# A change to a kernel

A Trainium2 kernel in raw Bass for eight cores. Each change is traced through the code before it is run; then its result is given, and at the end why.

## The inputs

From the reference program:

~~~python
D_MODEL = 1024
BATCH = 4
SEQ = 4096
DEPTH = 2
PLE_DIM = 256
POOL_WINDOWS = (2, 4, 8, 16)
N_POOL_GROUPS = 4
POOL_WIDTH = D_MODEL
POOL_GROUP_DIM = POOL_WIDTH // N_POOL_GROUPS
SGU_WIDTH = D_MODEL
SGU_CHUNK = 128
SGU_GROUPS = 8
SGU_GROUP_DIM = SGU_WIDTH // SGU_GROUPS
N_BRANCH = 2
IN_WIDTH = POOL_WIDTH + 2 * SGU_WIDTH + N_BRANCH * D_MODEL
D_FF = 4 * D_MODEL
EPS = 1e-6
kernel_name = "hybrid_pool_sgu_gated_block"
def setup_inputs(seed: int = 0) -> dict:
    key = jax.random.key(seed)
    ks = jax.random.split(key, 24)
    def nrm(k, shape, scale):
        return jax.random.normal(k, shape, jnp.float32) * scale
    def gain(k, shape):
        return 1.0 + 0.05 * jax.random.normal(k, shape, jnp.float32)
    L, D = DEPTH, D_MODEL
    return {
        "x": nrm(ks[0], (BATCH, SEQ, D), 1.0),
        "p": nrm(ks[1], (DEPTH, BATCH, SEQ, PLE_DIM), 1.0),
        "pre_mix_g": gain(ks[2], (L, D)),
        "w_in": nrm(ks[3], (L, D, IN_WIDTH), D ** -0.5),
        "b_in": nrm(ks[4], (L, IN_WIDTH), 0.02),
        "pool_w": nrm(ks[5], (L, N_POOL_GROUPS, POOL_GROUP_DIM, POOL_GROUP_DIM), POOL_GROUP_DIM ** -0.5),
        "pool_scale": gain(ks[6], (L, POOL_WIDTH)),
        "sgu_ln_g": gain(ks[7], (L, SGU_WIDTH)),
        "sgu_ln_b": nrm(ks[8], (L, SGU_WIDTH), 0.02),
        "sgu_w_s": nrm(ks[9], (L, SGU_GROUPS, SGU_CHUNK, SGU_CHUNK), SGU_CHUNK ** -0.5),
        "sgu_b_s": 1.0 + 0.1 * jax.random.normal(ks[10], (L, SGU_GROUPS, SGU_CHUNK), jnp.float32),
        "w_pa": nrm(ks[11], (L, POOL_WIDTH, D), POOL_WIDTH ** -0.5),
        "w_pb": nrm(ks[12], (L, SGU_WIDTH, D), SGU_WIDTH ** -0.5),
        "w_o": nrm(ks[13], (L, D, D), D ** -0.5),
        "post_mix_g": gain(ks[14], (L, D)),
        "pre_ffn_g": gain(ks[15], (L, D)),
        "w_ff1": nrm(ks[16], (L, D, D_FF), D ** -0.5),
        "w_ff2": nrm(ks[17], (L, D_FF, D), D_FF ** -0.5),
        "post_ffn_g": gain(ks[18], (L, D)),
        "w_ple_gate": nrm(ks[19], (L, D, D), D ** -0.5),
        "w_ple_proj": nrm(ks[20], (L, PLE_DIM, D), PLE_DIM ** -0.5),
        "post_ple_g": gain(ks[21], (L, D)),
    }
~~~

## The kernel

This version passes the check below. Parts that the changes do not touch are left out, as marked.

~~~python
import numpy as np
import concourse.bass as bass
import concourse.mybir as mybir
from contextlib import ExitStack
from concourse.bass_utils import run_bass_kernel_spmd
F32 = mybir.dt.float32
BF16 = mybir.dt.bfloat16
AF = mybir.ActivationFunctionType
ALU = mybir.AluOpType
D = 1024
L = 2
NCORES = 8
OWN = 2048
HALO = 128
NTOK = OWN + HALO
TT = 512
NTILE = 4
OWN0 = 32
COLS = OWN0 + TT
EPS = 1e-6
NBLK = 36
NCONST = L * 96 + 128 + 80
NWBUF = 4
BLK = 4096
SHORT_POOLW, SHORT_PROJ = 10, 34
V_PREMIX, V_POSTMIX, V_PREFFN, V_POSTFFN, V_POSTPLE, V_PSCALE, V_LNG, V_LNB = range(8)
# ... lines 27 to 33 left out
NS_COL = 0.417
# ... lines 35 to 40 left out
class Op:
    __slots__ = ("i", "eng", "fns", "ns", "deps", "sem", "inc", "table", "nominal", "late", "tok", "users",
                 "left", "ready", "end", "due")
    def __init__(self, i, eng, fns, ns, deps, sem, inc, table, nominal, late):
        self.i, self.eng, self.fns, self.ns, self.deps = i, eng, fns, ns, deps
# ... lines 46 to 52 left out
class Prog:
    ENG = ("pe", "act", "dve", "pool", "sp")
# ... lines 55 to 61 left out
    def add_sem(self, key, handle):
        self.semh[key] = handle
    def _record(self, eng, fns, ns, reads, writes, sem, inc, table=None, late=0.0):
# ... lines 65 to 72 left out
        op = Op(len(self.ops), eng, fns, ns, deps, sem, inc, table, self.clock, late)
# ... lines 74 to 83 left out
    def op(self, eng, ns, fn, reads=(), writes=(), table=None, late=0.0):
        return self._record(eng, [fn], ns, reads, writes, eng, 1, table, late)
    def group(self, fns, ns, reads=(), writes=()):
        return self._record("pe", fns, ns, reads, writes, "pe", 1)
    def dma(self, eng, sem, fn, ns, reads=(), writes=()):
        return self._record(eng, [fn], ns, reads, writes, sem, 16)
# ... lines 90 to 107 left out
    def _backward(self):
# ... lines 109 to 119 left out
        while n:
            best = None
            for k in self.ENG:
                if k in self.FREE:
                    ps = pools[k]
# ... lines 125 to 173 left out
    def _forward(self):
# ... lines 175 to 191 left out
        while left:
            best = None
            for k in self.ENG:
                if k in self.FREE:
                    ps = pools[k]
# ... lines 197 to 199 left out
                    pick, key = None, None
                    for o in ps:
# ... lines 202 to 206 left out
                        if key is None or (x, o.i) < key:
                            pick, key = o, (x, o.i)
# ... lines 209 to 253 left out
    def build(self, final_eng, final):
# ... lines 255 to 260 left out
        for k in self.ENG:
            seen = {}
            q = self.q[k]
            for o in order[k]:
# ... lines 265 to 267 left out
                q.append(lambda e, fn=o.fns[-1], s=s, n=o.inc: fn(e).then_inc(s, n))
            if k == final_eng:
                self._waits(k, final, seen, q)
    def _waits(self, k, deps, seen, q):
        need = {}
        for d in deps:
            key, val = d.tok
# ... lines 275 to 278 left out
            if need.get(key, 0) < val:
                need[key] = val
        for key, val in need.items():
            seen[key] = val
            s = self.semh[key]
            q.append(lambda e, s=s, val=val: e.wait_ge(s, val))
def R(n, const=False):
    return [Res(const) for _ in range(n)]
def act_ns(n, psum, ptrs=0):
    return (136.0 if psum else 190.0) + 0.833 * n + 93.0 * ptrs
def dve_ns(n, psum, rate=1.0):
    return (115.0 if psum else 185.0) + 1.042 * n / rate
def build_nc():
    nc = bass.Bass("TRN2", target_bir_lowering=False)
    xT = nc.dram_tensor("xT", [128, 8, NTOK], F32, kind="ExternalInput").ap()
    pT = nc.dram_tensor("pT", [L, 128, 2, NTOK], F32, kind="ExternalInput").ap()
    wst = nc.dram_tensor("wst", [L, NBLK, 128, BLK], F32, kind="ExternalInput").ap()
    cpack_d = nc.dram_tensor("cpack", [128, NCONST], F32, kind="ExternalInput").ap()
    bvrow_d = nc.dram_tensor("bvrow", [2, L * 1024], F32, kind="ExternalInput").ap()
# ... lines 298 to 303 stand in the diff
            return es.enter_context(nc.sbuf_tensor(name, shape, dt))
        WB = sb("WB", [128, NWBUF, BLK], BF16)
        BF = sb("BF", [128, 1024], F32)
        WSB = sb("WSB", [128, 1024], BF16)
        VB2 = sb("VB2", [2, L * 1024], BF16)
        CPACK = sb("CPACK", [128, NCONST], F32)
        CV = CPACK[:, 0:L * 64]
        BIN = CPACK[:, L * 64:L * 96]
        CM = CPACK[:, L * 96:L * 96 + 128]
        PC = CPACK[:, L * 96 + 128:NCONST]
        ONEB = sb("ONEB", [128, 128], BF16)
# ... lines 315 to 317 left out
        TMP = sb("TMP", [128, 3, 528], F32)
        S1 = sb("S1", [128, COLS], F32)
        S2 = sb("S2", [128, COLS], F32)
        ZH = sb("ZH", [128, L, 8, 16], F32)
        T16 = sb("T16", [128, 16], F32)
        ST = sb("ST", [128, 2, 2, 6], F32)
        MVA = sb("MVA", [128, 2, 5, 2], F32)
# ... lines 325 to 331 stand in the diff
        rZH = [R(8) for _ in range(L)]
        rC, rOne = Res(), Res()
        rRSTD, rNMR = Res(), Res()
        class Stream:
            def __init__(self, s):
                self.s = s
                n = "AB"[s]
                self.xoff = 16 if s == 0 else 32
                self.X = sb("X" + n, [128, 8, COLS - self.xoff], F32)
                self.rX = R(8)
                self.off, self.U, self.rU, self.cb = [], [], [], []
                for i in range(7):
                    off = (0 if i in (0, 6) else 16) if s == 0 else 32
                    self.off.append(off)
                    self.rU.append(R(8))
                    self.cb.append((COLS - off) * 2)
                both = sb("U56" + n, [128, 8 * (2 * COLS - self.off[5] - self.off[6])], BF16)
                w5 = 8 * (COLS - self.off[5])
# ... lines 350 to 363 left out
                for key in ("x", "o", "p", "e0", "e1"):
                    P.add_sem(key + n, es.enter_context(nc.semaphore("s_" + key + n)))
            def u(self, i, c, a, b):
                w = COLS - self.off[i]
                o = self.off[i]
                return self.U[i][:, c * w + a - o: c * w + b - o]
# ... lines 370 to 385 left out
            def x(self, c, a, b):
                return self.X[:, c, a - self.xoff: b - self.xoff]
            def rb(self, a, b):
                return self.RB[:, a - self.xoff: b - self.xoff]
        SA, SB = Stream(0), Stream(1)
# ... lines 391 to 394 left out
        psn = [0]
        def banks(n):
            b = psn[0]
            if b + n > 8:
                b = 0
            psn[0] = (b + n) % 8
            return list(range(b, b + n))
# ... lines 402 to 406 left out
        def blocks(a, b):
            n = b - a
            if n <= 512:
                return [(a, n)]
            h = n // 2
            return [(a, h), (a + h, h)]
        def ps(bks, cbl):
            w = cbl[0][1]
            if len(bks) == 1:
                return PS[:, bks[0], 0:w]
# ... lines 417 to 431 stand in the diff
        def w_take(n):
            i = wstate["cons"]
            wstate["cons"] += n
            return [(i + j) % NWBUF for j in range(n)]
        def cv(l, vi, c):
            col = (l * 8 + vi) * 8 + c
            return CV[:, col:col + 1]
        def load_first():
            for d in range(4):
                P.dma("sp" if d % 2 == 0 else "act", "f%d" % d, lambda e, d=d: e.dma_start(
                    out=SA.X[:, 2 * d:2 * d + 2, :], in_=xT[:, 2 * d:2 * d + 2, HALO - 16:HALO + TT]), 2000.0,
                    writes=SA.rX[2 * d:2 * d + 2])
                if d == 0:
                    P.dma("act", "cst", lambda e: e.dma_start(out=CPACK[:], in_=cpack_d), 700.0, writes=[rC])
# ... lines 446 to 448 left out
            w_issue(SA.rX)
# ... lines 450 to 452 left out
        def load_x(S, t):
            a = OWN0 if t else 16
            c0 = HALO + t * TT - (OWN0 - a)
# ... lines 456 to 465 left out
        rC.const = rOne.const = True
# ... lines 467 to 472 left out
        NTH = SA.flat(1, 4224, 1024, BF16)
        rNTH = SA.rr(1, 4224, 6272)
        VTH = SA.flat(4, 4224, 1024)
        rVTH = SA.rr(4, 4224, 8320)
        def load_x_early(S, t):
            c0 = HALO + t * TT
# ... lines 479 to 497 left out
        def sgu_setup2(l):
            wsf, rwsf = rw[0]
            for hh in range(2):
                bk = banks(1)
                P.group([lambda e, bk=bk, hh=hh: e.matmul(
                    PS[:, bk[0], :], ONEF[:], wsf[:, hh * 512:(hh + 1) * 512], start=True, stop=True)],
                    4 * 512 * NS_COL, reads=[rOne] + rwsf, writes=[rPS[bk[0]]])
                for h4 in range(4):
                    h = hh * 4 + h4
                    sl = slice(h * 128, (h + 1) * 128)
                    P.op("dve", dve_ns(128, True), lambda e, bk=bk, h4=h4, sl=sl, h=h: e.scalar_tensor_tensor(
                        out=BF[:, sl], in0=PS[:, bk[0], h4 * 128:(h4 + 1) * 128], scalar=cv(l, V_LNB, h),
                        in1=BF[:, sl], op0=ALU.mult, op1=ALU.add),
                        reads=[rPS[bk[0]], rC, rBF], writes=[rBF])
        def bias_setup():
            v = SB.flat(2, 0, 2048)[0:2, :]
            vh = SB.flat(3, 0, 2048, BF16)[0:2, :]
            vf = SB.flat(4, 0, 2048)[0:2, :]
            r2, r3, r4 = SB.rU[2], SB.rU[3], SB.rU[4]
            P.dma("sp", "bv", lambda e: e.dma_start(out=v, in_=bvrow_d), 300.0, writes=r2)
            P.op("dve", 1200.0, lambda e: e.tensor_copy(out=vh, in_=v), reads=r2, writes=r3)
            P.op("dve", 1200.0, lambda e: e.tensor_copy(out=vf, in_=vh), reads=r3, writes=r4)
            P.op("dve", 2300.0, lambda e: e.scalar_tensor_tensor(
# ... lines 521 to 531 stand in the diff
        def rsqrt_of(dst, rdst, bks, cbl):
            n = sum(w for _, w in cbl)
            P.op("act", act_ns(n, True, 1), lambda e: e.activation(
                out=sv(dst, cbl), in_=ps(bks, cbl), func=AF.Ln, bias=EPSC[:, 0:1], scale=1.0 / D),
                reads=[rPS[bk] for bk in bks] + [rOne], writes=[rdst], table="ln")
            P.op("act", act_ns(n, False), lambda e: e.activation(out=dst, in_=dst, func=AF.Exp, scale=-0.5),
                 reads=[rdst], writes=[rdst], table="ln")
        class Pass:
            def __init__(self, S, st, l):
                self.S, self.l = S, l
                self.t = 2 * st + S.s
                self.halo = self.t == 0
                self.zr = ((0 if l == 0 else 16) if self.halo else OWN0, COLS)
                self.r = (16 if (self.halo and l == 0) else OWN0, COLS)
                self.cbs = blocks(*self.r)
                self.zcbs = blocks(*self.zr)
                self.n = self.r[1] - self.r[0]
                self.early = st > 0 and l == 0
                self.last = l == L - 1
            def sq(self, dc, a, b):
# ... lines 552 to 557 stand in the diff
                return self.S.x(dc, a, b), [self.S.rX[dc]]
            def premix_squares(self):
                a, b = (16, COLS) if self.halo else (OWN0, COLS)
                for dc in range(8):
                    xi, rx = self.xin(dc, a, b)
                    P.op("act", act_ns(b - a, False), lambda e, dc=dc, xi=xi: e.activation(
                        out=self.sq(dc, a, b), in_=xi, func=AF.Square), reads=rx, writes=self.rsq(dc))
            def premix_norm(self):
                S, l = self.S, self.l
                a, b = (16, COLS) if self.halo else (OWN0, COLS)
                cbl = blocks(a, b)
                bks = tail_ones(self.sq, self.rsq, cbl)
                rsqrt_of(S.rb(a, b), S.rRB, bks, cbl)
                for dc in range(8):
                    xi, rx = self.xin(dc, a, b)
                    P.op("dve", dve_ns(b - a, False), lambda e, dc=dc, xi=xi: e.scalar_tensor_tensor(
                        out=S.u(0, dc, a, b), in0=xi, scalar=cv(l, V_PREMIX, dc), in1=S.rb(a, b),
                        op0=ALU.mult, op1=ALU.mult), reads=rx + [S.rRB, rC], writes=[S.rU[0][dc]])
# ... lines 576 to 592 left out
            def fm(self, b, rhs, rrhs, nk, evac, cbl=None, fis=range(4), kstride=512, kouter=False, perk=False,
                   after=None):
                cbl = cbl or self.cbs
                n = sum(w for _, w in cbl)
                fis = list(fis)
                def mm(bk, k, fi, c0, w):
                    return lambda e: e.matmul(PS[:, bk, 0:w], WB[:, b, k * kstride + fi * 128: k * kstride + (fi + 1) * 128],
                                              rhs(k, c0, c0 + w), start=(k == 0), stop=(k == nk - 1))
                if kouter:
                    per = 4 // len(cbl)
                    for s0 in range(0, len(fis), per):
                        sub = fis[s0:s0 + per]
                        bkm = {fi: banks(len(cbl)) for fi in sub}
                        allb = [rPS[bk] for fi in sub for bk in bkm[fi]]
                        for k in range(nk):
                            fns = [mm(bkm[fi][ci], k, fi, c0, w) for fi in sub for ci, (c0, w) in enumerate(cbl)]
                            P.group(fns, n * len(sub) * NS_COL, reads=[rW[b]] + rrhs(k), writes=allb)
                            if k % 2 and k < nk - 1:
                                yield
                        for fi in sub:
                            evac(fi, bkm[fi])
                        yield
                    return
                for idx, fi in enumerate(fis):
                    bks = banks(len(cbl))
                    wr = [rPS[bk] for bk in bks]
                    step = 1 if (perk and idx == 0) else 8
                    for k0 in range(0, nk, step):
                        ks = range(k0, k0 + step)
                        fns = [mm(bks[ci], k, fi, c0, w) for k in ks for ci, (c0, w) in enumerate(cbl)]
                        P.group(fns, n * step * NS_COL, reads=[rW[b]] + [r for k in ks for r in rrhs(k)], writes=wr)
                        if k0 + step < nk and (k0 + step) % 8 == 0:
                            yield
                    evac(fi, bks)
                    if after is not None:
                        after(fi)
                    yield
            def h(self, k, a, b):
                return self.S.u(0, k, a, b)
            def rh(self, k):
                return [self.S.rU[0][k]]
            def z_half(self, b, half):
                S = self.S
                def evac(fi, bks):
# ... lines 637 to 690 left out
            def v_stage(self, bs):
                S, l = self.S, self.l
                for c in self.chunks():
                    for half in range(2):
# ... lines 695 to 705 left out
                        fns = [lambda e, k=k, lhs=lhs, b=b, bk=bk: e.matmul(
# ... lines 707 to 723 left out
            def v_normed(self):
                S = self.S
                for c in self.chunks():
                    if c < 0:
                        src, rs, dst, rd = VTH, rVTH, NTH, rNTH
                    else:
                        src, rs = self.vt(c)
# ... lines 731 to 734 left out
            def in_half(self, b, unit, func, table, bcol, half, after=None):
                S, l = self.S, self.l
                x0, x1 = self.r
                def evac(fi, bks):
# ... lines 739 to 750 left out
            def gb_half(self, b, half):
                return self.in_half(b, 5, AF.Sigmoid, "sigmoid", 24, half,
                                    after=lambda fi: self.sgu_head(half * 4 + fi))
            def sgu_gate(self, h, src, rs, a, b):
# ... lines 755 to 764 left out
                P.op("dve", dve_ns(n, True), lambda e: e.scalar_tensor_tensor(
                    out=out, in0=in0, scalar=cv(l, V_LNG, h), in1=in1, op0=ALU.mult, op1=ALU.add),
                    reads=rs + [rC, rBF], writes=[rTMP[tb]])
                P.op("dve", dve_ns(n, False), lambda e: e.tensor_tensor(
                    out=S.u(3, h, a, b), in0=TMP[:, tb, 0:n], in1=S.u(3, h, a, b), op=ALU.mult),
                    reads=[rTMP[tb], S.rU[3][h]], writes=[S.rU[3][h]])
            def sgu_halo(self):
                bk = banks(1)[0]
                fns = [lambda e, h=h: e.matmul(
                    PS[:, bk, h * 16:(h + 1) * 16], NTH[:, h * 128:(h + 1) * 128],
                    WSB[:, h * 128 + 112:(h + 1) * 128], start=True, stop=True) for h in range(8)]
                P.group(fns, 600.0, reads=rNTH + [rWSB], writes=[rPS[bk]])
                for h in range(8):
                    self.sgu_gate(h, PS[:, bk, h * 16:(h + 1) * 16], [rPS[bk]], 16, 32)
            def sgu_head(self, h):
                S = self.S
                bk = banks(1)[0]
                fns = [lambda e, c=c: e.matmul(
                    PS[:, bk, c * 128:(c + 1) * 128], S.flat(2, c * 2048 + h * 256, 128, BF16),
# ... lines 784 to 817 stand in the diff
                def evac(fi, bks):
                    oc = half * 4 + fi
                    ga = sv(S.u(4, oc, a, b), self.cbs)
# ... lines 821 to 827 stand in the diff
                a, b = self.r
                def evac(fi, bks):
                    oc = half * 4 + fi
                    gb = S.u(5, oc, a, b)
                    P.op("dve", dve_ns(self.n, True), lambda e: e.tensor_tensor(
                        out=sv(gb, self.cbs), in0=ps(bks, self.cbs), in1=sv(gb, self.cbs), op=ALU.mult),
                        reads=[rPS[bk] for bk in bks] + [S.rU[5][oc]], writes=[S.rU[5][oc]])
                    P.op("dve", dve_ns(self.n, False, 2), lambda e: e.tensor_tensor(
                        out=gb, in0=gb, in1=S.u(4, oc, a, b), op=ALU.add),
                        reads=[S.rU[5][oc], S.rU[4][oc]], writes=[S.rU[5][oc]])
                yield from self.fm(blk, lambda k, c0, c1: S.u(3, k, c0, c1), lambda k: [S.rU[3][k]], 8, evac,
                                   perk=(half == 0))
                w_done(S)
            def evac_O(self, units, oc, bks, vi):
                S, l = self.S, self.l
# ... lines 843 to 851 stand in the diff
                        reads=rp + [rC], writes=ro)
                else:
                    P.op("dve", dve_ns(self.n, True), lambda e: e.tensor_scalar(
                        out=sv(o, self.cbs), in0=ps(bks, self.cbs), scalar1=cv(l, vi, oc), scalar2=None, op0=ALU.mult),
                        reads=rp + [rC], writes=ro)
            def o_half(self, blk, half):
                S = self.S
                yield from self.fm(blk, lambda k, c0, c1: S.u(5, k, c0, c1), lambda k: [S.rU[5][k]], 8,
# ... lines 860 to 869 stand in the diff
                a, b = self.r
                n = self.n
                for d0 in range(0, 8, 2):
                    o, ro = S.f(units, d0, a, b, 2)
                    P.op("dve", dve_ns(2 * n, False), lambda e, o=o: e.tensor_tensor(
                        out=o, in0=o, in1=S.rb(a, b).unsqueeze(1).broadcast_to([128, 2, n]), op=ALU.mult),
                        reads=ro + [S.rRB], writes=ro)
                    if vi is None:
                        xv = S.X[:, d0:d0 + 2, a - S.xoff: b - S.xoff]
                        P.op("dve", dve_ns(2 * n, False), lambda e, o=o, xv=xv: e.tensor_tensor(
                            out=xv, in0=xv, in1=o, op=ALU.add), reads=ro + S.rX[d0:d0 + 2], writes=S.rX[d0:d0 + 2])
                    for dc in (d0, d0 + 1):
                        if vi is not None:
                            o1, ro1 = S.f(units, dc, a, b)
                            P.op("dve", dve_ns(n, False), lambda e, dc=dc, o1=o1: e.scalar_tensor_tensor(
                                out=S.x(dc, a, b), in0=o1, scalar=cv(l, vi, dc), in1=S.x(dc, a, b),
                                op0=ALU.mult, op1=ALU.add), reads=ro1 + [S.rX[dc], rC], writes=[S.rX[dc]])
                        if hunit is not None:
                            if hvi is not None:
                                P.op("act", act_ns(n, False, 1), lambda e, dc=dc: e.activation(
                                    out=S.u(hunit, dc, a, b), in_=S.x(dc, a, b), func=AF.Identity, scale=cv(l, hvi, dc)),
                                    reads=[S.rX[dc], rC], writes=[S.rU[hunit][dc]])
                            else:
                                P.op("act", act_ns(n, False), lambda e, dc=dc: e.activation(
# ... lines 894 to 900 stand in the diff
            def ff1_block(self, blk, j):
                S = self.S
                a, b = self.r
                def evac(fi, bks):
                    u, c = self.acts(j * 4 + fi)
                    tb = tmp()
                    t = TMP[:, tb, 0:self.n]
                    rp = [rPS[bk] for bk in bks]
                    P.op("act", act_ns(self.n, True), lambda e: e.activation(
                        out=sv(t, self.cbs), in_=ps(bks, self.cbs), func=AF.Relu), reads=rp, writes=[rTMP[tb]])
                    P.op("dve", dve_ns(self.n, True), lambda e: e.tensor_tensor(
                        out=sv(S.u(u, c, a, b), self.cbs), in0=ps(bks, self.cbs), in1=sv(t, self.cbs), op=ALU.mult),
                        reads=rp + [rTMP[tb]], writes=[S.rU[u][c]])
                yield from self.fm(blk, self.h, self.rh, 8, evac, kouter=(j == 0))
                w_done(S)
            def ffn_eps(self):
# ... lines 917 to 928 stand in the diff
                    op0=ALU.mult, op1=ALU.add), reads=rp, writes=[S.rRB])
                P.op("dve", dve_ns(self.n, False), lambda e: e.scalar_tensor_tensor(
                    out=S.rb(a, b), in0=S.rb(a, b), scalar=EPS, in1=S.rb(a, b), op0=ALU.mult, op1=ALU.mult),
                    reads=[S.rRB], writes=[S.rRB])
            def ff2_block(self, blk, j):
                S = self.S
                def rhs(k, c0, c1):
                    u, c = self.acts(k)
                    return S.u(u, c, c0, c1)
                def rrhs(k):
                    u, c = self.acts(k)
                    return [S.rU[u][c]]
                yield from self.fm(blk, rhs, rrhs, 32, lambda fi, bks: self.evac_O((6, 0), j, bks, V_POSTFFN),
                                   fis=[0], kstride=128)
                w_done(S)
# ... lines 944 to 950 stand in the diff
                    op0=ALU.mult, op1=ALU.add), reads=[rPS[bk] for bk in bks] + [S.rRB], writes=[S.rRB])
                for fn, sc in ((AF.Ln, 1.0), (AF.Exp, -0.5)):
                    P.op("act", act_ns(self.n, False), lambda e, fn=fn, sc=sc: e.activation(
                        out=rb_, in_=rb_, func=fn, scale=sc), reads=[S.rRB], writes=[S.rRB], table="ln")
                self.residual((6, 0), hunit=2)
            def load_p(self):
                S = self.S
                a, b = self.r
                c0 = HALO + self.t * TT - (OWN0 - a)
                P.dma("pool", "pA" if S.s == 0 else "pB", lambda e: e.dma_start(
                    out=S.PB[:, :, 0:self.n], in_=pT[self.l, :, :, c0:c0 + self.n]), 1500.0, writes=[S.rPB])
            def ple_stage(self, bs):
                S = self.S
                a, b = self.r
                bp = bs[1]
                for half in range(2):
                    gate = {}
                    def evac(fi, bks, half=half, gate=gate):
# ... lines 969 to 974 left out
                    def after(fi, half=half, gate=gate):
                        oc = half * 4 + fi
# ... lines 977 to 979 left out
                        rp = [rPS[bk] for bk in bks]
                        fns = [lambda e, bk=bk, kc=kc, c0=c0, w=w: e.matmul(
# ... lines 982 to 989 left out
                        P.op("act", act_ns(self.n, False), lambda e: e.activation(
                            out=self.sq(oc, a, b), in_=o, func=AF.Square), reads=ro, writes=self.rsq(oc))
                    if half == 0:
                        yield from self.ple_first(bs[0], evac, after)
                        w_done(S)
                    else:
                        yield from self.fm(bs[2], lambda k, c0, c1: S.u(2, k, c0, c1), lambda k: [S.rU[2][k]], 8, evac,
                                           after=after)
                w_done(S, 2)
            def ple_first(self, blk, evac, after):
                S = self.S
                pend = []
                def ev(fi, bks):
                    pend.append((fi, bks))
                for _ in self.fm(blk, lambda k, c0, c1: S.u(2, k, c0, c1), lambda k: [S.rU[2][k]], 8, ev, kouter=True):
                    while pend:
                        fi, bks = pend.pop(0)
                        evac(fi, bks)
# ... lines 1008 to 1014 stand in the diff
                    t = self.t
                    for dc in range(8):
                        stores.append(P.dma("sp", "oA" if S.s == 0 else "oB", lambda e, dc=dc: e.dma_start(
                            out=outT[:, dc, t * TT:(t + 1) * TT], in_=S.x(dc, OWN0, COLS)), 900.0, reads=[S.rX[dc]]))
        stores = []
        def w_done(S, n=1):
            if S.s == 1:
                for _ in range(n):
                    w_issue()
        def run(gens, inserts=()):
            ins = sorted(inserts, key=lambda x: x[0])
            i = 0
            for gen in gens:
                for _ in gen:
                    while ins and ins[0][0] <= i:
                        ins.pop(0)[1]()
# ... lines 1031 to 1036 stand in the diff
                reads=SA.rMV + SB.rMV + [rOne], writes=[rRSTD], table="ln")
            P.op("act", 210.0, lambda e: e.activation(out=RSTD[:], in_=RSTD[:], func=AF.Exp, scale=-0.5),
                 reads=[rRSTD], writes=[rRSTD], table="ln")
            P.op("dve", 100.0, lambda e: e.scalar_tensor_tensor(
                out=NMR[:], in0=MVA[:, :, :, 0], scalar=-1.0, in1=RSTD[:], op0=ALU.mult, op1=ALU.mult),
                reads=SA.rMV + SB.rMV + [rRSTD], writes=[rNMR])
        P.op("dve", 60.0, lambda e: e.memset(MVA[:], 1.0), writes=SA.rMV + SB.rMV)
# ... lines 1044 to 1049 left out
        for st in range(NTILE // 2):
            for l in range(L):
                A, B = Pass(SA, st, l), Pass(SB, st, l)
                nxt = (st, 1) if l == 0 else ((st + 1, 0) if st + 1 < NTILE // 2 else None)
                def both(n, gens, ia=(), ib=()):
                    bs = w_take(n)
                    run(gens(A, bs), ia)
                    run(gens(B, bs), ib)
                if prev is None:
                    bs = w_take(3)
# ... lines 1060 to 1065 left out
                    run([B.u_half(bs[1], 1)])
                    run([A.z_half(bs[2], 0)])
                    sgu_setup2(l)
                    run([B.z_half(bs[2], 0)])
                else:
                    both(3, lambda T, w: [T.u_half(w[0], 0), T.u_half(w[1], 1), T.z_half(w[2], 0)],
                         [(0, prev.post_ple), (0, B.premix_squares), (9, B.premix_norm), (10, lambda: sgu_setup2(l))])
                if prev is not None and prev.last:
                    load_x(SB, B.t)
                bs = w_take(3)
                run([A.v_stage(bs), A.ga_half(bs[2], 0)])
                run([B.v_stage(bs)])
                v_norm()
                A.v_normed()
                B.v_normed()
                run([B.ga_half(bs[2], 0)])
# ... lines 1082 to 1089 stand in the diff
                     [(0, B.post_mix), (4, A.ffn_eps), (11, A.ffn_eps2)], [(4, B.ffn_eps)])
                A.load_p()
                B.load_p()
                both(3, lambda T, w: [T.ff1_block(w[j], 3 + j) for j in range(3)], [(1, B.ffn_eps2)])
                both(2, lambda T, w: [T.ff1_block(w[j], 6 + j) for j in range(2)])
                both(2, lambda T, w: [T.ff2_block(w[j], j) for j in range(2)])
                both(3, lambda T, w: [T.ff2_block(w[j], 2 + j) for j in range(3)])
                both(3, lambda T, w: [T.ff2_block(w[j], 5 + j) for j in range(3)], (), [(0, A.post_ffn)])
                bs = w_take(3)
                if nxt is not None and A.last:
                    load_x_early(SA, 2 * nxt[0])
                run([A.ple_stage(bs)], [(0, B.post_ffn)])
                if nxt is not None:
                    sgu_setup(nxt[1], SA, 2, 0)
                if nxt is not None and B.last:
                    load_x_early(SB, 2 * nxt[0] + 1)
                ins = [(0, A.post_ple)]
# ... lines 1107 to 1115 left out
        with nc.Block() as block:
            @block.tensor
            def _(e):
# ... lines 1119 to 1121 left out
            def _(e):
# ... lines 1123 to 1125 left out
            def _(e):
# ... lines 1127 to 1129 left out
            def _(e):
# ... lines 1131 to 1133 left out
            def _(e):
                for f in P.q["sp"]:
                    f(e)
    return nc
def _fm8(v):
    return np.ascontiguousarray(v.reshape(8, 128).T)
def _blk_k512(W, col0):
    K = W.shape[0]
    return W[:, col0:col0 + 512].reshape(K // 128, 128, 512).transpose(1, 0, 2).reshape(128, -1)
def _build_wstream(inp):
    ws = np.zeros((L, NBLK, 128, BLK), np.float32)
    for l in range(L):
        w_in = inp["w_in"][l]
# ... lines 1147 to 1153 stand in the diff
        for j in range(8):
            ws[l, 17 + j] = _blk_k512(inp["w_ff1"][l], j * 512)
        w2 = inp["w_ff2"][l]
        for j in range(8):
            ws[l, 25 + j] = w2[:, j * 128:(j + 1) * 128].reshape(32, 128, 128).transpose(1, 0, 2).reshape(128, BLK)
        for half in range(2):
            ws[l, 33 + 2 * half] = _blk_k512(inp["w_ple_gate"][l], half * 512)
        ws[l, SHORT_PROJ, :, :2048] = inp["w_ple_proj"][l].reshape(2, 128, 1024).transpose(1, 0, 2).reshape(128, 2048)
    return ws
_NC_CACHE = {}
def make_in_maps(inp):
    x, p = inp["x"], inp["p"]
    B, S, _ = x.shape
    wst = _build_wstream(inp)
    cvec = np.zeros((128, L * 64), np.float32)
    names = ["pre_mix_g", "post_mix_g", "pre_ffn_g", "post_ffn_g", "post_ple_g", "pool_scale", "sgu_ln_g", "sgu_ln_b"]
    for l in range(L):
# ... lines 1171 to 1176 left out
        for gi, c0 in enumerate((0, 1024, 3072, 4096)):
# ... lines 1178 to 1185 left out
        b, half = c // 2, c % 2
# ... lines 1187 to 1206 left out
def kernel(**inputs):
    inp = {k: np.asarray(v, dtype=np.float32) for k, v in inputs.items()}
    B, S, _ = inp["x"].shape
# ... lines 1210 to 1216 left out
        b, half = c // 2, c % 2
# ... lines 1218 to 1220 left out
~~~

## The check

Each version is built for the chip and then run in the instruction-level simulator with its race detector on. The run must end, and the outputs must be finite and agree with the reference within bounds. A version can fail by a data race, a semaphore race, a deadlock, NaN or inf, wrong values, a read of memory that it has not written, or a refusal by the build. The simulator fills memory that was never written with NaN and refuses most reads of bytes that still belong to an earlier tile.

## Change 1, to the kernel above

~~~diff
--- before.py
+++ after.py
@@ -298,6 +298,7 @@
     wsT_d = nc.dram_tensor("wsT", [128, L * 1024], F32, kind="ExternalInput").ap()
     bsbc_d = nc.dram_tensor("bsbc", [128, L * 1024], F32, kind="ExternalInput").ap()
     outT = nc.dram_tensor("outT", [128, 8, OWN], F32, kind="ExternalOutput").ap()
+    wfold = nc.dram_tensor("wfold", [L, 2, 128, BLK], BF16, kind="Internal").ap()
     P = Prog()
     with ExitStack() as es:
         def sb(name, shape, dt):
@@ -325,7 +326,7 @@
         RSTD = sb("RSTD", [128, 2, 5], F32)
         NMR = sb("NMR", [128, 2, 5], F32)
         PS = es.enter_context(nc.psum_tensor("PS", [128, 8, 512], F32))
-        for key in Prog.ENG + ("cst", "bv", "ws", "bs", "xh", "f0", "f1", "f2", "f3") + tuple("w%d" % i for i in range(NWBUF)):
+        for key in Prog.ENG + ("cst", "fo", "bv", "ws", "bs", "xh", "f0", "f1", "f2", "f3") + tuple("w%d" % i for i in range(NWBUF)):
             P.add_sem(key, es.enter_context(nc.semaphore("s_" + key)))
         rW, rPS, rTMP, rST = R(NWBUF), R(8), R(3), R(2)
         rBF, rWSB, rVB2, rS1, rS2, rT16 = (Res() for _ in range(6))
@@ -417,15 +418,24 @@
             return PS[:, bks[0]:bks[0] + 2, 0:w]
         def sv(ap, cbl):
             return ap if len(cbl) == 1 else ap.rearrange("p (b w) -> p b w", b=2)
-        stream = [(l, j) for _ in range(NTILE // 2) for l in range(L) for j in range(NBLK)]
+        stream = [(st, l, j) for st in range(NTILE // 2) for l in range(L) for j in range(NBLK)
+                  if st == 0 or j != SHORT_POOLW]
+        rFD = [R(2) for _ in range(L)]
+        rFB = [R(4), R(4)]
         wstate = {"issued": 0, "cons": 0}
         def w_issue(behind=()):
             i = wstate["issued"]
             if i >= len(stream):
                 return
-            l, j = stream[i]
+            st, l, j = stream[i]
             b = i % NWBUF
             n = 2048 if j in SHORT_BLKS else BLK
+            if st > 0 and j in (SHORT_POOLW + 1, SHORT_POOLW + 2):
+                h = j - SHORT_POOLW - 1
+                P.dma("pool", "w%d" % b, lambda e: e.dma_start(out=WB[:, b, :], in_=wfold[l, h]), 0.9 * n,
+                      reads=list(behind) + [rFD[l][h]], writes=[rW[b]])
+                wstate["issued"] += 1
+                return
             P.dma("pool", "w%d" % b,
                   lambda e: e.dma_start(out=WB[:, b, 0:n], in_=wst[l, j, :, 0:n]), 1.6 * n, reads=list(behind), writes=[rW[b]])
             wstate["issued"] += 1
@@ -521,11 +531,11 @@
                 out=VB2[:], in0=vf, scalar=PC[0:2, 65:66], in1=v, op0=ALU.mult, op1=ALU.add),
                 reads=r2 + r4 + [rC], writes=[rVB2])
             rVB2.const = True
-        def tail_ones(sq, rsq, cbl):
+        def tail_ones(sq, rsq, cbl, nc=8):
             bks = banks(len(cbl))
-            for dc in range(8):
+            for dc in range(nc):
                 fns = [lambda e, bk=bk, dc=dc, c0=c0, w=w: e.matmul(
-                    PS[:, bk, 0:w], ONEB[:], sq(dc, c0, c0 + w), start=(dc == 0), stop=(dc == 7))
+                    PS[:, bk, 0:w], ONEB[:], sq(dc, c0, c0 + w), start=(dc == 0), stop=(dc == nc - 1))
                     for bk, (c0, w) in zip(bks, cbl)]
                 P.group(fns, sum(w for _, w in cbl) * NS_COL, reads=[rOne] + rsq(dc), writes=[rPS[bk] for bk in bks])
             return bks
@@ -552,6 +562,18 @@
                 return self.S.u(1, dc, a, b)
             def rsq(self, dc):
                 return [self.S.rU[1][dc]]
+            def square(self, dc, a, b, src, reads, psum, cbl, rp=()):
+                S = self.S
+                two = S.U[1].bitcast(F32).rearrange("p (c t) -> p c t", c=4)
+                t = [two[:, 2 + i, a - S.off[1]: b - S.off[1]] for i in range(2)]
+                rt = [S.rU[1][4 + 2 * i: 6 + 2 * i] for i in range(2)]
+                i = dc % 2
+                P.op("act", act_ns(b - a, psum), lambda e: e.activation(out=sv(t[i], cbl), in_=src, func=AF.Square),
+                     reads=reads, writes=rt[i] + list(rp))
+                if i:
+                    P.op("dve", dve_ns(b - a, False), lambda e: e.tensor_tensor(
+                        out=self.sq(dc // 2, a, b), in0=t[0], in1=t[1], op=ALU.add),
+                        reads=rt[0] + rt[1], writes=self.rsq(dc // 2))
             def xin(self, dc, a, b):
                 if self.early:
                     return self.S.f((5, 6), dc, a, b)
@@ -784,34 +806,6 @@
                     WSB[:, h * 128:(h + 1) * 128], start=True, stop=True) for c in range(4)]
                 P.group(fns, 512 * NS_COL, reads=S.rU[2] + [rWSB], writes=[rPS[bk]])
                 self.sgu_gate(h, PS[:, bk, 0:512], [rPS[bk]], OWN0, COLS)
-            def pm_stage(self, b4):
-                S, l = self.S, self.l
-                a, b = self.r
-                for gi in range(8):
-                    g, dh = gi // 2, gi % 2
-                    bks = banks(len(self.cbs))
-                    fns = []
-                    for cc in range(2):
-                        for bk, (c0, w) in zip(bks, self.cbs):
-                            o0 = (g * 2 + cc) * 256 + dh * 128
-                            fns.append(lambda e, bk=bk, o0=o0, g=g, cc=cc, c0=c0, w=w: e.matmul(
-                                PS[:, bk, 0:w], WB[:, b4, o0:o0 + 128], S.u(1, 2 * g + cc, c0, c0 + w),
-                                start=(cc == 0), stop=(cc == 1)))
-                    P.group(fns, 2 * self.n * NS_COL, reads=[rW[b4], S.rU[1][2 * g], S.rU[1][2 * g + 1]],
-                            writes=[rPS[bk] for bk in bks])
-                    rp = [rPS[bk] for bk in bks]
-                    out = sv(S.u(0, gi, a, b), self.cbs)
-                    if gi % 2 == 0:
-                        P.op("dve", dve_ns(self.n, True), lambda e, bks=bks, gi=gi, out=out: e.tensor_scalar(
-                            out=out, in0=ps(bks, self.cbs), scalar1=cv(l, V_PSCALE, gi), scalar2=None, op0=ALU.mult),
-                            reads=rp + [rC], writes=[S.rU[0][gi]])
-                    else:
-                        P.op("act", act_ns(self.n, True, 1), lambda e, bks=bks, gi=gi, out=out: e.activation(
-                            out=out, in_=ps(bks, self.cbs), func=AF.Identity, scale=cv(l, V_PSCALE, gi)),
-                            reads=rp + [rC], writes=[S.rU[0][gi]])
-                    if gi % 4 == 3:
-                        yield
-                w_done(S)
             def pa_half(self, blk, half):
                 S = self.S
                 a, b = self.r
@@ -821,7 +815,8 @@
                     P.op("dve", dve_ns(self.n, True), lambda e: e.tensor_tensor(
                         out=ga, in0=ps(bks, self.cbs), in1=ga, op=ALU.mult),
                         reads=[rPS[bk] for bk in bks] + [S.rU[4][oc]], writes=[S.rU[4][oc]])
-                yield from self.fm(blk, self.h, self.rh, 8, evac, perk=(half == 0))
+                yield from self.fm(blk, lambda k, c0, c1: S.u(1, k, c0, c1),
+                                   lambda k: [S.rU[1][k], rFB[half][k // 2]], 8, evac, perk=(half == 0))
                 w_done(S)
             def pb_half(self, blk, half):
                 S = self.S
@@ -843,9 +838,7 @@
                 a, b = self.r
                 rp = [rPS[bk] for bk in bks]
                 o, ro = S.f(units, oc, a, b)
-                P.op("act", act_ns(self.n, True), lambda e: e.activation(
-                    out=sv(self.sq(oc, a, b), self.cbs), in_=ps(bks, self.cbs), func=AF.Square),
-                    reads=rp, writes=self.rsq(oc) + rp)
+                self.square(oc, a, b, ps(bks, self.cbs), rp, True, self.cbs, rp)
                 if oc % 2:
                     P.op("act", act_ns(self.n, True, 1), lambda e: e.activation(
                         out=sv(o, self.cbs), in_=ps(bks, self.cbs), func=AF.Identity, scale=cv(l, vi, oc)),
@@ -860,10 +853,10 @@
                                    lambda fi, bks: self.evac_O((2, 3), half * 4 + fi, bks, V_POSTMIX),
                                    kouter=(half == 0))
                 w_done(S)
-            def norm(self):
+            def norm(self, nc):
                 S = self.S
                 a, b = self.r
-                bks = tail_ones(self.sq, self.rsq, self.cbs)
+                bks = tail_ones(self.sq, self.rsq, self.cbs, nc)
                 rsqrt_of(S.rb(a, b), S.rRB, bks, self.cbs)
             def residual(self, units, vi=None, hunit=None, hvi=None):
                 S, l = self.S, self.l
@@ -894,7 +887,7 @@
                                     out=S.u(hunit, dc, a, b), in_=S.x(dc, a, b), func=AF.Copy),
                                     reads=[S.rX[dc]], writes=[S.rU[hunit][dc]])
             def post_mix(self):
-                self.norm()
+                self.norm(4)
                 self.residual((2, 3), hunit=0, hvi=V_PREFFN)
             def acts(self, k):
                 return 2 + k // 8, k % 8
@@ -917,12 +910,11 @@
                 S = self.S
                 a, b = self.r
                 for dc in range(8):
-                    P.op("act", act_ns(self.n, False), lambda e, dc=dc: e.activation(
-                        out=self.sq(dc, a, b), in_=S.x(dc, a, b), func=AF.Square), reads=[S.rX[dc]], writes=self.rsq(dc))
+                    self.square(dc, a, b, S.x(dc, a, b), [S.rX[dc]], False, blocks(a, a + 1))
             def ffn_eps2(self):
                 S = self.S
                 a, b = self.r
-                bks = tail_ones(self.sq, self.rsq, self.cbs)
+                bks = tail_ones(self.sq, self.rsq, self.cbs, 4)
                 rp = [rPS[bk] for bk in bks]
                 P.op("dve", dve_ns(self.n, True), lambda e: e.tensor_scalar(
                     out=sv(S.rb(a, b), self.cbs), in0=ps(bks, self.cbs), scalar1=1.0 / D, scalar2=EPS,
@@ -944,7 +936,7 @@
             def post_ffn(self):
                 S = self.S
                 a, b = self.r
-                bks = tail_ones(self.sq, self.rsq, self.cbs)
+                bks = tail_ones(self.sq, self.rsq, self.cbs, 4)
                 rb_ = S.rb(a, b)
                 P.op("dve", dve_ns(self.n, True), lambda e: e.scalar_tensor_tensor(
                     out=sv(rb_, self.cbs), in0=ps(bks, self.cbs), scalar=1.0 / D, in1=sv(rb_, self.cbs),
@@ -1008,7 +1000,7 @@
                         after(fi)
                     yield
             def post_ple(self):
-                self.norm()
+                self.norm(8)
                 self.residual((3, 4), vi=V_POSTPLE)
                 if self.last:
                     S = self.S
@@ -1031,6 +1023,33 @@
                     i += 1
             for _, fn in ins:
                 fn()
+        def fold(l, bp, bs):
+            for i in range(8):
+                w = WB[:, bp, i * 256:(i + 1) * 256]
+                P.op("dve", dve_ns(256, False, 2), lambda e, w=w, i=i: e.tensor_scalar(
+                    out=w, in0=w, scalar1=cv(l, V_PSCALE, i), scalar2=None, op0=ALU.mult),
+                    reads=[rW[bp], rC], writes=[rW[bp]])
+            for half in range(2):
+                b = bs[half]
+                for g in range(4):
+                    bk = banks(2) if psn[0] < 7 else banks(2)
+                    for cc in range(2):
+                        fns = [lambda e, dc=dc, cc=cc, g=g, b=b, bk=bk: e.matmul(
+                            PS[:, bk[cc], :], WB[:, bp, (g * 2 + dc) * 256 + cc * 128:(g * 2 + dc) * 256 + cc * 128 + 128],
+                            WB[:, b, (g * 2 + dc) * 512:(g * 2 + dc + 1) * 512], start=(dc == 0), stop=(dc == 1))
+                            for dc in range(2)]
+                        P.group(fns, 2 * 512 * NS_COL, reads=[rW[bp], rW[b], rFB[half][g]], writes=[rPS[bk[cc]]])
+                    for cc in range(2):
+                        k = g * 2 + cc
+                        out = WB[:, b, k * 512:(k + 1) * 512]
+                        if cc:
+                            P.op("act", act_ns(512, True), lambda e, out=out, bk=bk: e.activation(
+                                out=out, in_=PS[:, bk[1], :], func=AF.Copy), reads=[rPS[bk[1]]], writes=[rFB[half][g]])
+                        else:
+                            P.op("dve", dve_ns(512, True), lambda e, out=out, bk=bk: e.tensor_copy(
+                                out=out, in_=PS[:, bk[0], :]), reads=[rPS[bk[0]]], writes=[rFB[half][g]])
+                P.dma("sp", "fo", lambda e, half=half, b=b: e.dma_start(out=wfold[l, half], in_=WB[:, b, :]), 4000.0,
+                      reads=rFB[half] + [rW[b]], writes=[rFD[l][half]])
         def v_norm():
             P.op("act", 300.0, lambda e: e.activation(
                 out=RSTD[:], in_=MVA[:, :, :, 1], func=AF.Ln, bias=EPSC[:, 0:1], scale=1.0),
@@ -1082,8 +1101,21 @@
                 if st == 0 and l == 0:
                     A.sgu_halo()
                 both(3, lambda T, w: [T.z_half(w[0], 1), T.ga_half(w[1], 1), T.gb_half(w[2], 0)])
-                both(3, lambda T, w: [T.gb_half(w[0], 1), T.pm_stage(w[1]), T.pa_half(w[2], 0)])
-                both(2, lambda T, w: [T.pa_half(w[0], 1), T.pb_half(w[1], 0)])
+                if st == 0:
+                    bs = w_take(4)
+                    run([A.gb_half(bs[0], 1)])
+                    fold(l, bs[1], bs[2:])
+                    w_done(B.S)
+                    run([B.gb_half(bs[0], 1)])
+                    bs = bs[2:]
+                else:
+                    bs = w_take(1)
+                    run([A.gb_half(bs[0], 1)])
+                    run([B.gb_half(bs[0], 1)])
+                    bs = w_take(2)
+                run([A.pa_half(bs[0], 0), A.pa_half(bs[1], 1)])
+                run([B.pa_half(bs[0], 0), B.pa_half(bs[1], 1)])
+                both(1, lambda T, w: [T.pb_half(w[0], 0)])
                 both(3, lambda T, w: [T.pb_half(w[0], 1), T.o_half(w[1], 0), T.o_half(w[2], 1)],
                      (), [(0, A.post_mix)])
                 both(3, lambda T, w: [T.ff1_block(w[j], j) for j in range(3)],
@@ -1147,7 +1179,7 @@
         order = [1024, 1536, 0, 2048, 2560, 3072, 512, 3584, 4096, 4608]
         for j, c0 in enumerate(order):
             ws[l, j] = _blk_k512(w_in, c0)
-        ws[l, SHORT_POOLW, :, :2048] = inp["pool_w"][l].reshape(4, 2, 128, 256).transpose(2, 0, 1, 3).reshape(128, 2048)
+        ws[l, SHORT_POOLW, :, :2048] = inp["pool_w"][l].transpose(0, 2, 1).reshape(4, 2, 128, 256).transpose(2, 0, 1, 3).reshape(128, 2048)
         for i, name in enumerate(("w_pa", "w_pb", "w_o")):
             for half in range(2):
                 ws[l, 11 + 2 * i + half] = _blk_k512(inp[name][l], half * 512)
~~~

### Trace

1. The diff in order.
 - `wfold`: Internal DRAM, bf16, [2, 2, 128, 4096]. New semaphore `fo`.
 - `stream`: entries gain `st`, and `SHORT_POOLW` is dropped for st=1. New resources `rFD`, `rFB`. In `w_issue`, j=11 and 12 at st=1 load from `wfold`.
 - `tail_ones`: takes `nc`, 4 or 8 chunks.
 - `square`: fp32 squares go into the upper half of U1, and pair sums into `sq(dc // 2)`.
 - `pm_stage` removed; `pa_half` reads U1 and `rFB`.
 - `evac_O`, `norm`, `post_mix`, `ffn_eps`, `ffn_eps2`, `post_ffn`, `post_ple`: use `square` or the chunk count.
 - `fold`: scales the pool block, multiplies it into the two `w_pa` blocks in place, and stores them to `wfold`.
 - Main loop: `w_take(4)`, `fold` and `w_done(B.S)` at st=0, with a different split at st=1.
 - Host: `pool_w` is transposed.

2. Is the folded algebra right? The host gives partition = output d within dc, then g, dc, and 256 input columns c. `fold` multiplies slice i = 2g+dc by `cv(l, V_PSCALE, i)`, which is a per-partition scale of d. The product is `lhsT.T @ rhs`, so out[c, n] = sum over d of pool_w[c, d]·scale[d]·w_pa[d, n]. Slices: g=0 reads columns 0..511 of the pool block and rows k=0,1; g=3 reads columns 1536..2047 and k=6,7. The output for cc goes to k=2g+cc, which is the channel chunk that U1 holds. The algebra is correct.

3. Does the in-place write overtake a read? Both cc groups read `rFB[half][g]`, and both are recorded before either copy writes `rFB[half][g]`. The copies therefore carry a dependency on both groups. `pa_half` reads `rFB[half][k // 2]`, and the store reads `rFB[half]`. `banks(2)` gives adjacent free banks, and each copy reads its own bank. The copies write bf16 SBUF from PSUM on VectorE and ScalarE, which both may read PSUM. This closes.

4. Does `square` fit? For A, U1 has 8·528 bf16, which is 4·528 fp32. Slots 2 and 3 cover bf16 chunks 4..7, and the resources are `rU[1][4:6]` and `rU[1][6:8]`. Pair sums land in chunks 0..3. The first pair (dc=0,1) writes chunk 0, the last (dc=6,7) writes chunk 3, and `nc=4` reads exactly those. B is the same with 512. `ple_stage` still squares all eight chunks with `self.sq(oc)`, and `post_ple` passes 8. Pool data in U1 is read by `pa_half` before `o_half` writes there, ordered through `rU[1]`.

5. Who writes `wfold` before st=1 reads it? The store writes `rFD[l][half]`, and the st=1 load reads `rFD[l][h]` with h = 0 for j=11 and 1 for j=12. Stream length at st=1 is 35 blocks per layer, matching one `w_take(1)` plus `w_take(2)` without a pool block. That closes by the read dependency.

6. Does `fo` have a problem? Each layer issues two DMAs with +16 on one semaphore. The block that replaces `bs[2]` has a write-after-read on the first store, value 16, while the second store may be in flight. The Trainium skill's DMA page says that two DMAs in flight sharing a semaphore can fill each other's count. Whether `_record` chains DMAs of one semaphore is in left-out lines, so this stays possible, not shown.

7. Which buffer does `w_done(B.S)` after `fold` refill? `w_done` calls `w_issue`, which uses `i = wstate["issued"]` and `b = i % NWBUF`: always the next slot round the ring, never a named one. Take st=0, l=0. Consumption before the new code is w_take(3)+3+3 = 9 blocks (u0, u1, z0; v0, v1, ga0; z1, ga1, gb0). `w_take(4)` then takes stream items 9, 10, 11, 12: slots 1, 2, 3, 0, holding gb1, pool, pa0, pa1. All four must be resident for `fold` to read pa1, so 13 issues have been made, and the next item is 13.

8. The order as recorded: `A.gb_half(bs[0], 1)` reads slot 1; `fold` uses slots 2, 3, 0; `w_done(B.S)` issues item 13, with 13 % 4 = 1. Item 13 has j=13, which the host packs as `w_pb` half 0. Its DMA writes `rW[1]`, waiting on A's reads. Only after this does `B.gb_half(bs[0], 1)` get recorded, with `bs[0]` = 1 and a read of `rW[1]`. Its last writer is now the j=13 DMA, so the tracked dependency makes B's matmuls wait for `w_pb`.

9. Does some path keep gb1 alive? The removed lines ran `both(3, ...)`, where B finished gb1 before the pool block was released, so releases were in ring order. Now the release comes ahead of B's use. The number issued at the start is partly in left-out lines. With a lead of only three, item 12 would not be issued when `fold` reads slot 0; `fold` would use item 8 (gb0), and the late item 12 would then land unfolded on that slot. Either lead gives wrong weights. At l=1 the consumed count is 36+9 = 45, slot 1 again, with the same overlap.

10. What comes out? B's gate units 4..7 become sigmoid of h times `w_pb` half 0 plus the gb bias. Both weights are scaled by about 1024^-0.5, so the gate is finite and unrelated to the right one. `pb_half` multiplies by it, and the result enters the residual for every st=0 token of B, in both layers. Later blocks return to step: B's own `w_done` refills slot 2 with item 14, and `pb_half` finds item 13 in slot 1. Nothing hangs, nothing unwritten is read, and the dependencies order every access.

11. Weighing: the early ring release is met on every schedule, and finite wrong outputs for stream B at st=0 are expected. The shared `fo` semaphore is a second, possible fault that depends on left-out lines. The forecast is wrong values.

Verdict before the run: it gives wrong values (chance of passing: 4 in 100).

### Result

The version failed with a semaphore race.

~~~text
SemaphoreRace: Pool (I-18831) waits for semaphore $106 s_fo >= 16, which can be met by SP (I-19237) (incremented it to 16) and also by SP (I-19240) (incremented it to 32): on hardware the wait may pass after either.
~~~

## Trying a fix

Step 6 found it: `s_fo` is `fo`, whose increments to 16 and 32 are layer 0's two stores, I-19237 and I-19240 on SP; Pool's wait for 16 cannot tell them apart. Each store needs its own semaphore. The early `w_done(B.S)` of step 8 also moves behind B's `gb_half`.

~~~diff
--- before.py
+++ after.py
@@ -327,5 +327,5 @@
         NMR = sb("NMR", [128, 2, 5], F32)
         PS = es.enter_context(nc.psum_tensor("PS", [128, 8, 512], F32))
-        for key in Prog.ENG + ("cst", "fo", "bv", "ws", "bs", "xh", "f0", "f1", "f2", "f3") + tuple("w%d" % i for i in range(NWBUF)):
+        for key in Prog.ENG + ("cst", "fo00", "fo01", "fo10", "fo11", "bv", "ws", "bs", "xh", "f0", "f1", "f2", "f3") + tuple("w%d" % i for i in range(NWBUF)):
             P.add_sem(key, es.enter_context(nc.semaphore("s_" + key)))
         rW, rPS, rTMP, rST = R(NWBUF), R(8), R(3), R(2)
@@ -1049,5 +1049,5 @@
                             P.op("dve", dve_ns(512, True), lambda e, out=out, bk=bk: e.tensor_copy(
                                 out=out, in_=PS[:, bk[0], :]), reads=[rPS[bk[0]]], writes=[rFB[half][g]])
-                P.dma("sp", "fo", lambda e, half=half, b=b: e.dma_start(out=wfold[l, half], in_=WB[:, b, :]), 4000.0,
+                P.dma("sp", "fo%d%d" % (l, half), lambda e, half=half, b=b: e.dma_start(out=wfold[l, half], in_=WB[:, b, :]), 4000.0,
                       reads=rFB[half] + [rW[b]], writes=[rFD[l][half]])
         def v_norm():
@@ -1106,6 +1106,6 @@
                     run([A.gb_half(bs[0], 1)])
                     fold(l, bs[1], bs[2:])
+                    run([B.gb_half(bs[0], 1)])
                     w_done(B.S)
-                    run([B.gb_half(bs[0], 1)])
                     bs = bs[2:]
                 else:
~~~

`fold` runs once per layer, so each of the four semaphores gets one store's 16 and no other increment can meet its wait. With the release moved, item 13 refills slot 1 after B's last read of gb1, and item 14 then refills the pool slot. Three more semaphores are a small cost. The left-out end of `in_half`, which likely releases its block, and the accuracy of the bf16 fold remain the risks. Chance of passing: 85 in 100.

The patched version passed the check.

The patched version passed, though it was not run on a chip. One semaphore per store cures the race and keeps the fold. The forecast's "Each store needs its own semaphore" asks more than the rule: a later store may share one if it is ordered after the wait, or after the stores that the wait counts. The pass does not test the moved `w_done(B.S)` alone, so that hunk's need rests on the code. Item 13 goes to slot 1 by `b = i % NWBUF`; which release issues it depends on the left-out first issues and on the left-out end of `in_half`.

## Why change 1 failed

The deciding rule, in the Trainium skill's DMA page, is that two DMAs in flight on one semaphore can fill each other's count, since a copy's engines finish independently. `_waits` emits only a threshold on a running total, and the two halves' stores name disjoint resources, so no printed line orders the second behind the first, or behind Pool's wait. A chip is therefore exposed: the refill could overwrite the slot before its store has read it, spoiling `wfold` for st=1 (not run).

Before the change there was no such store, and each weight slot's loads had a semaphore of their own, `"w%d" % b`, with a reload recorded as a write of `rW[b]` after the slot's readers.

The second fault has its own rule. `w_issue` refills the next slot of the ring, whichever block was finished, so releases have to follow the last reads in ring order. The old `both(3, ...)` kept that order.

The trace in hindsight. Step 6 had the cause: "a write-after-read on the first store, value 16, while the second store may be in flight". It left this as "possible, not shown" because whether `_record` chains the DMAs of one semaphore is in left-out lines. The message shows that the two stores were not chained.

Step 11 then ranked it behind wrong values. A semaphore race is reported as the run proceeds, whereas values are compared only after the run ends, so the race was met first.

Steps 7 to 10 describe a second fault that the printed lines support. The failing run stopped before any value was compared, so it did not show it.

The last sentence of step 10 is false where it says that "the dependencies order every access": the wait on the first store does not order it. Step 5's conclusion holds even with the shared `fo`: the refill of `bs[3]`'s slot waits for both stores of its layer, a total of 32 and then 64, before st=1 loads `wfold`.

To carry over. When a change puts several DMAs on one semaphore, and something waits for a total below the last, check whether each DMA that the wait does not count is ordered after the wait, or after the DMAs that it does count. If one is ordered after neither, the wait is a race, and it can be reported before any value is compared.
